# A change to a kernel

A Trainium2 kernel in raw Bass. Each change is traced through the code before it is run; then its result is given, and at the end why.

## The inputs

From the reference program:

~~~python
D_MODEL = 1024
BATCH = 1
SEQ = 256
DEPTH = 1
CHUNK = 64
N_MEM = 256
HEAD_DIM = 64
D_MIX = D_MODEL
FOX_HEADS = D_MIX // 2 // HEAD_DIM
CHK_HEADS = D_MIX // 2 // HEAD_DIM
D_FOX = FOX_HEADS * HEAD_DIM
D_CHK = CHK_HEADS * HEAD_DIM
LEFT_CHUNKS = 8
BAND = (LEFT_CHUNKS + 1) * CHUNK
MAX_REL = 128
N_REL = 2 * MAX_REL + 1
Q_BLOCK = 128
MEM_HEADS = 4
MEM_HEAD_DIM = D_MODEL // MEM_HEADS
D_FF = 4 * D_MODEL
EPS = 1e-6
D_IN = 3 * D_FOX + FOX_HEADS + 3 * D_CHK
GDN_HEAD_K = 128
GDN_HEAD_V = 128
GDN_HEADS = D_MODEL // GDN_HEAD_V
GDN_CONV = 4
GDN_CHUNK = 64
GDN_QK_DIM = GDN_HEADS * GDN_HEAD_K
GDN_V_DIM = GDN_HEADS * GDN_HEAD_V
GDN_CONV_DIM = 2 * GDN_QK_DIM + GDN_V_DIM
ATT_HEAD_DIM = 128
ATT_HEADS = D_MODEL // ATT_HEAD_DIM
ATT_KV_HEADS = 2
ATT_Q_DIM = ATT_HEADS * ATT_HEAD_DIM
ATT_KV_DIM = ATT_KV_HEADS * ATT_HEAD_DIM
IDX_HEADS = 8
IDX_DIM = 64
TOPK_MAX = 256
ROPE_THETA = 500000.0
ROPE_FRACTION = 4
D_FF_2 = 4 * D_MODEL
_drawn_inputs = setup_inputs
def setup_inputs(seed=0):
    out = dict(first_inputs(seed))
    for name, value in second_inputs(seed + 1).items():
        if name != "x":
            out[name + "_2"] = value
    return out
def setup_inputs(seed=0):
    import zlib
    import numpy as np
    out = dict(_drawn_inputs(seed))
    spreads = {}
    factors = {'norm_mix_g_2': 6.238,
     'gdn_norm_g_2': 8.0,
     'q_norm_g_2': 23.12,
     'k_norm_g_2': 22.991,
     'norm_mlp_g_2': 15.334}
    for name, (base, spread) in spreads.items():
        noise = np.random.default_rng([zlib.crc32(name.encode()), seed]).standard_normal(out[name].shape)
        drawn = base * np.exp(spread * noise) if base else spread * noise
        out[name] = __import__('jax').numpy.asarray(drawn.astype(out[name].dtype))
    for name, factor in factors.items():
        out[name] = (out[name] * factor).astype(out[name].dtype)
    return out
~~~

## The kernel

This version passes the check below. Parts that the changes do not touch are left out, as marked.

~~~python
from contextlib import ExitStack
import numpy as np
import concourse.bass as bass
from concourse import mybir
F32 = mybir.dt.float32
F32R = mybir.dt.float32r
ALU = mybir.AluOpType
ACT = mybir.ActivationFunctionType
AX_X = mybir.AxisListType.X
P = 128
S = 256
NT = S // P
# ... lines 13 to 18 stand in the diff
CHUNK, MAX_REL = 64, 128
MH, MD = 4, 256
FF = 4096
GH, GD = 8, 128
AH, AKV, AD = 8, 2, 128
IH, ID = 8, 64
# ... lines 25 to 32 stand in the diff
LEVELS = 7
# ... lines 34 to 51 left out
    for cc, cs, half in ((C_COS, C_SIN, AR), (C_ICOS, C_ISIN, IR)):
# ... lines 53 to 61 left out
V_GAIN, V_NARROW = 0, 8 * KC
# ... lines 63 to 78 left out
def weight_units(w):
    units, of = [], {}
    def rows(name, c0, n, k0, kc):
        return w[name][0, k0 * P:(k0 + kc) * P, c0:c0 + n].rearrange("(c p) n -> p c n", p=P)
    def group(tag, form, name, c0, ncol, kchunks=KC):
        ids = []
        if form == "B":
            for c in range(c0, c0 + ncol, 256):
                ids.append(len(units))
                units.append(dict(form="B", src=rows(name, c, 256, 0, KC), banks=[None]))
        else:
            for c in range(c0, c0 + ncol, 512):
                for k in range(0, kchunks, 4):
# ... lines 92 to 98 stand in the diff
    group("cq", "B", "w_in", O_CQ, 512)
    group("ck", "B", "w_in", O_CK, 512)
    group("cv", "A", "w_in", O_CV, 512)
# ... lines 102 to 110 stand in the diff
    group("aq", "A", "w_in_2", O_AQ, 1024)
    group("qkv", "B", "w_in_2", O_QKV, 3 * D)
    group("z", "A", "w_in_2", O_Z, D)
# ... lines 114 to 125 stand in the diff
            if u["form"] == "A" and bank % 2:
                raise ValueError("pairs of banks are aligned")
# ... lines 128 to 138 left out
    def wait(self, eng, sem, k=1):
        key = (id(eng), id(sem))
        self.seen[key] = self.seen.get(key, 0) + k
        eng.wait_ge(sem, self.seen[key])
def build_program(nc, w, consts, small, rel, out):
    units, of = weight_units(w)
    NU = len(units)
    ctx = ExitStack()
    with ctx:
        def sb(name, shape, dt=F32, at=ctx):
# ... lines 149 to 157 stand in the diff
        xn = sb("xn", [P, NT, D])
        cst = sb("cst", [P, N_CONST])
        sm = sb("sm", [P, N_SMALL])
        gcol = sm[:, V_GAIN:V_NARROW].rearrange("p (j c) -> p j c", c=KC)
# ... lines 162 to 167 left out
        stat = sb("stat", [P, 64])
        rstd = sb("rstd", [P, 64])
# ... lines 170 to 172 left out
        half = sb("half", [P, 32])
        junk = sb("junk", [P, 512])
# ... lines 175 to 188 left out
        mqT = sb("mqT", [P, KC, S], at=r1)
# ... lines 190 to 196 left out
        mem = y
# ... lines 198 to 203 left out
        hid_hi = sb("hid_hi", [P, FF // P, S], F32R, at=r2)
        hid_lo = sb("hid_lo", [P, FF // P, S], F32R, at=r2)
        hid_r = sb("hid_r", [P, 2, 512], at=r2)
        hid_v = sb("hid_v", [P, 2, 512], at=r2)
# ... lines 208 to 260 left out
        acc = [ctx.enter_context(nc.psum_tensor(f"acc{i}", [P, 512], F32)) for i in range(4)]
        aux = [ctx.enter_context(nc.psum_tensor(f"aux{i}", [P, 512], F32)) for i in range(4)]
        w_loaded = [sem(f"w_loaded{i}") for i in range(RAW_SLOTS)]
        w_hi_done, w_lo_done, unit_done = sem("w_hi_done"), sem("w_lo_done"), sem("unit_done")
        tile_done = sem("tile_done")
        acc_free = [sem(f"acc_free{i}") for i in range(4)]
        x_in, id_in, gain_in, mem_in, cst_in, small_in, rel_in, gpost_in = [sem(n) for n in (
            "x_in", "id_in", "gain_in", "mem_in", "cst_in", "small_in", "rel_in", "gpost_in")]
        ss_done, rstd_done, diag_done, nt_tr, nt_hi, nt_lo = [sem(n) for n in (
            "ss_done", "rstd_done", "diag_done", "nt_tr", "nt_hi", "nt_lo")]
        ws_hi_done, ws_lo_done, ws_mm, narrow_copied, narrow_done = [sem(n) for n in (
            "ws_hi_done", "ws_lo_done", "ws_mm", "narrow_copied", "narrow_done")]
        set_done, rel_done = sem("set_done"), sem("rel_done")
# ... lines 274 to 281 stand in the diff
            "set2_done", "ik_done", "rope_i", "iqT_mm", "iqT_copied")]
        idx_mm, idx_relu, idx_acc, aqk_ss, aqk_rms, aqk_scaled, aqk_done, aT_mm, aT_copied = [sem(n) for n in (
            "idx_mm", "idx_relu", "idx_acc", "aqk_ss", "aqk_rms", "aqk_scaled", "aqk_done", "aT_mm", "aT_copied")]
        conv_done, conv2_done, tanh_done, qkv_done = [sem(n) for n in ("conv_done", "conv2_done", "tanh_done", "qkv_done")]
        gate_tanh, tok_mm, tok_copied, tok_sq, tok_ss, tok_rms, tok_done = [sem(n) for n in (
# ... lines 287 to 289 left out
        bt_done, u_done, t_done, y_mm, y_copied, ty_mm, yu_mm = [sem("inv_" + n) for n in (
            "bt", "u", "t", "y_mm", "y_copied", "ty_mm", "yu_mm")]
        r_mm, r_copied, qs_mm, qs_done, o_mm, o_done, o_ss, o_rms, merged_done = [sem("out_" + n) for n in (
            "r_mm", "r_copied", "qs_mm", "qs_done", "o_mm", "o_done", "o_ss", "o_rms", "merged")]
# ... lines 294 to 300 stand in the diff
                act.wait_ge(w_loaded[u % RAW_SLOTS], 16 * (u // RAW_SLOTS + 1))
                if u >= SPLIT_SLOTS:
                    act.wait_ge(unit_done, u - SPLIT_SLOTS + 1)
            cs = slice(0, 2048) if q is None else slice(q * 512, (q + 1) * 512)
            act.activation(w_hi[u % SPLIT_SLOTS][:, cs], w_raw[u % RAW_SLOTS][:, cs], ACT.Copy).then_inc(
                w_hi_done, 4 if q is None else 1)
# ... lines 307 to 313 stand in the diff
            for k in range(KC):
                pe.matmul(o, ws_hi[:, k, cs], h_hi[:, k, :], start=k == 0, stop=False)
# ... lines 316 to 321 left out
        def narrow_tr(pe, n):
            N.wait(pe, narrow_copied)
            for t in range(NT):
                i = pe.transpose(aux[1][:, t * n:(t + 1) * n], narrow[0:n, t * P:(t + 1) * P], cst[0:n, C_ID:C_ID + n])
            i.then_inc(narrow_done, 1)
# ... lines 327 to 333 stand in the diff
                    pe.wait_ge(w_lo_done, 4 * u + (part + 1 if q["form"] == "A" else 2 * part + 2))
            if q["before"] is not None and parts[0] == 0:
# ... lines 336 to 356 stand in the diff
                    cs = slice(kk * 512, (kk + 1) * 512)
                    chunk_ready(k)
                    for t in range(NT):
                        ts = slice(t * P, (t + 1) * P)
# ... lines 361 to 364 left out
            else:
                for part in parts:
# ... lines 367 to 369 left out
                    for k in range(4 * (part % 2), 4 * (part % 2) + 4):
                        cs = slice(k * 256 + m * P, k * 256 + (m + 1) * P)
                        if m == 0:
                            chunk_ready(k)
                        pe.matmul(o, wh[:, cs], hi[:, k, :], start=k == 0, stop=False)
                        pe.matmul(o, wh[:, cs], lo[:, k, :], start=False, stop=False)
# ... lines 376 to 381 stand in the diff
                v -= 1
            return [(b, n + 1) for b, n in zip(q["banks"], units[v]["before"])]
# ... lines 384 to 387 left out
        def nt_act_stats(act, n, src, ready=None):
            for t in range(NT):
                for g in range(2):
                    if ready is not None:
                        ready(g, t)
# ... lines 393 to 420 stand in the diff
        def nt_pe(pe, n, src, banks=range(4)):
            for t in range(NT):
                if GAIN[n] is not None:
                    N.wait(pe, diag_done)
                for j in banks:
                    for kk in range(2):
                        k = 2 * j + kk
                        o, piece = aux[j][:, kk * S + t * P:kk * S + (t + 1) * P], src[:, t, k * P:(k + 1) * P]
# ... lines 429 to 435 left out
        def nt_act(act, n, hi):
            for j in range(4):
                N.wait(act, nt_tr)
                for kk in range(2):
                    k = 2 * j + kk
                    g = 1.0 if GAIN[n] is None else gcol[:, GAIN[n], k:k + 1]
                    act.activation(hi[:, k, :], aux[j][:, kk * S:(kk + 1) * S], ACT.Copy, scale=g).then_inc(nt_hi, 1)
        def nt_dve(dve, n, hi, lo):
            for j in range(4):
                for kk in range(2):
                    k = 2 * j + kk
                    if kk == 0:
                        N.wait(dve, nt_hi, 2)
# ... lines 449 to 454 stand in the diff
        def evac_a(act, u, dsts, scale=1.0):
            act.wait_ge(unit_done, u + 1)
# ... lines 457 to 544 left out
        def dsa_items():
            items = []
            for h in range(AH):
                kv = h // (AH // AKV)
                for t in range(NT):
                    ts, nk = slice(t * P, (t + 1) * P), (t + 1) * P
                    items.append(dict(nk=nk, scale=float(AD) ** -0.5, dv=AD, qk=[(aqT[:, h, ts], akT[:, kv, 0:nk])],
                                      bias=selb[:, t, 0:nk],
                                      v=[av[:, b, kv * AD:(kv + 1) * AD] for b in range(t + 1)],
# ... lines 554 to 610 stand in the diff
        def advance_lo(dve, u, q=None):
            if u + AHEAD < NU:
                unit_lo(dve, u + AHEAD, q)
        EVAC_B = {"fq": (fqT, 0.125), "fk": (fkT, 1.0), "cq": (cqT, 0.125), "ck": (ckT, 1.0), "mk": (mkT, 1.0), "mq": (mqT, 0.0625)}
# ... lines 615 to 618 left out
        def act_group(act, tag):
            for j in range(len(of[tag])):
                advance_hi(act, of[tag][j])
                if j:
                    evacuate(act, tag, j - 1)
            evacuate(act, tag, len(of[tag]) - 1)
        def evacuate(act, tag, j):
            u = of[tag][j]
            if tag in EVAC_B:
                dst, scale = EVAC_B[tag]
                evac_b(act, u, dst[:, 2 * j:2 * j + 2, :], scale)
            elif tag in EVAC_A and units[u]["last"]:
                evac_a(act, u, [EVAC_A[tag][:, t, :] for t in range(NT)])
            elif tag == "mv" and units[u]["last"]:
                g = j // 2
                evac_a(act, u, [mv[:, t, g * 512:(g + 1) * 512] for t in range(NT)])
            elif tag == "iq" and units[u]["last"]:
                evac_a(act, u, [iqk[:, t, 0:IH, :].rearrange("p h d -> p (h d)") for t in range(NT)])
            elif tag == "aq" and units[u]["last"]:
                g = j // 2
                evac_a(act, u, [aqk[:, t, 4 * g:4 * g + 4, :].rearrange("p h d -> p (h d)") for t in range(NT)])
            elif tag == "akv" and units[u]["last"]:
                act.wait_ge(unit_done, u + 1)
                for t in range(NT):
                    b = units[u]["banks"][t]
                    act.activation(aqk[:, t, AH:, :].rearrange("p h d -> p (h d)"), acc[b][:, 0:AKV * AD], ACT.Copy)
                    act.activation(av[:, t, :], acc[b][:, AKV * AD:], ACT.Copy).then_inc(acc_free[b], 1)
# ... lines 646 to 661 left out
        def attention_dve(dve, items, i0, between):
            for i in range(len(items) + 2):
                if i < len(items):
                    at_dve_mask(dve, i0 + i, items[i])
# ... lines 666 to 671 stand in the diff
        g16 = [gate8[:, j, :].rearrange("p (t h) -> p t h", t=NT) for j in range(8)]
        BETA, EG, A_EXP = g16[7], g16[5], gate8[:, 3, 0:8]
        def gates2_act(act):
            N.wait(act, g2_in)
# ... lines 676 to 1177 left out
        def merge_dve(dve, n, g):
# ... lines 1179 to 1184 left out
            dve.drain()
# ... lines 1186 to 1193 stand in the diff
        def wait_added(eng, tag, g, t):
            b, n = released(of[tag][(g + 1) * len(of[tag]) // 2 - 1])[t]
            eng.wait_ge(acc_free[b], n)
# ... lines 1197 to 1203 left out
        def _(sp):
# ... lines 1205 to 1210 left out
            for u in range(NU):
# ... lines 1212 to 1216 left out
                if u == 5:
                    sp.dma_start(relb[:], rel).then_inc(rel_in, 16)
                if u in gpos:
                    name, n = gpos[u]
                    if n:
# ... lines 1222 to 1228 stand in the diff
                for t in range(NT):
                    wait_added(sp, "down", g, t)
                    cs = slice(g * 512, (g + 1) * 512)
                    sp.dma_start(out[t * P:(t + 1) * P, cs], x[:, t, cs]).then_inc(stored, 16)
# ... lines 1233 to 1249 stand in the diff
            aqk_pool(pool)
# ... lines 1251 to 1253 left out
            inv_pool(pool, 0, lambda l: None)
# ... lines 1255 to 1261 stand in the diff
                if g == 0:
# ... lines 1263 to 1300 left out
            act.wait_ge(y_done, len(FOX))
# ... lines 1302 to 1338 stand in the diff
            act_unit(act, "iq", 0)
# ... lines 1340 to 1406 left out
            res_act(act, 1)
# ... lines 1408 to 1424 stand in the diff
        def _(dve):
            dve.memset(half[:], -0.5).then_inc(set_done, 1)
# ... lines 1427 to 1464 left out
            def between(i):
# ... lines 1466 to 1468 left out
                if i == len(FOX) // 2 + 3:
                    nt_dve_diag(dve, "y", 0)
# ... lines 1471 to 1514 stand in the diff
            gates2_dve_in(dve)
# ... lines 1516 to 1585 left out
# ... lines 1586 to 1625 stand in the diff
            mm("fq", fresh=True)
# ... lines 1627 to 1639 left out
            pe.wait_ge(gate_ct, 1)
# ... lines 1641 to 1647 stand in the diff
                if i // 4 < len(MEMU):
# ... lines 1649 to 1653 left out
# ... lines 1654 to 1673 stand in the diff
            mm("iq", 1)
# ... lines 1675 to 1718 left out
# ... lines 1719 to 1729 stand in the diff
# ... lines 1730 to 1744 left out
~~~

## The check

Each version is built for the chip and then run in the instruction-level simulator with its race detector on. The run must end, and the outputs must be finite and agree with the reference within bounds. A version can fail by a data race, a semaphore race, a deadlock, NaN or inf, wrong values, a read of memory that it has not written, or a refusal by the build. The simulator fills memory that was never written with NaN and refuses most reads of bytes that still belong to an earlier tile.

## Change 1, to the kernel above

~~~diff
--- before.py
+++ after.py
@@ -13,6 +13,7 @@
 D = 1024
 KC = D // P
 EPS = 1e-6
+ROOT_D = 1.0 / 32
 NEG = -1e30
 FH, FD = 8, 64
 DFOX = FH * FD
@@ -25,8 +26,8 @@
 TOPK = 64
 ROPE_THETA = 500000.0
 AR, IR = AD // 8, ID // 8
-RAW_SLOTS = 3
-SPLIT_SLOTS = 2
+RAW_SLOTS = 4
+SPLIT_SLOTS = 3
 AHEAD = SPLIT_SLOTS - 1
 C_ID, C_CAUSAL, C_ZERO, C_SEL, C_DMASK = 0, 128, 384, 640, 648
 C_LEVEL = C_DMASK + P
@@ -92,7 +93,7 @@
                     ids.append(len(units))
                     units.append(dict(form="A", src=rows(name, c, 512, k, 4), k0=k, first=k == 0,
                                       last=k == kchunks - 4, banks=[None, None]))
-        of[tag] = ids
+        of[tag] = of.get(tag, []) + ids
     group("fq", "B", "w_in", O_FQ, 512)
     group("fk", "B", "w_in", O_FK, 512)
     group("fv", "A", "w_in", O_FV, 512)
@@ -102,9 +103,11 @@
     group("mk", "B", "w_mk", 0, D)
     group("mv", "A", "w_mv", 0, D)
     group("out", "A", "w_out", 0, D)
-    group("mq", "B", "w_mq", 0, D)
+    group("mq", "A", "w_mq", 0, 512)
+    group("mq", "B", "w_mq", 512, 512)
     group("mo", "A", "w_mo", 0, D)
-    group("ff1", "B", "w_ff1", 0, FF)
+    group("ff1", "A", "w_ff1", 0, 512)
+    group("ff1", "B", "w_ff1", 512, FF - 512)
     group("ff2", "A", "w_ff2", 0, D, FF // P)
     group("akv", "A", "w_in_2", O_AKV, 512)
     group("iq", "A", "w_in_2", O_IQ, 512)
@@ -114,12 +117,9 @@
     group("ga", "A", "w_in_2", O_GA, D)
     group("gb", "A", "w_in_2", O_GB, D)
     group("out2", "A", "w_out_2", 0, D)
-    group("up", "B", "w_mlp_up_2", 0, FF)
+    group("up", "A", "w_mlp_up_2", 0, 512)
+    group("up", "B", "w_mlp_up_2", 512, FF - 512)
     group("down", "A", "w_mlp_down_2", 0, D, FF // P)
-    for u in units:
-        u["tiles"] = False
-    for tag in ("out", "mo", "ff2", "out2", "down"):
-        units[of[tag][-1]]["tiles"] = True
     bank, uses = 0, [0] * 4
     for u in units:
         if u["form"] == "B" or u["first"]:
@@ -149,9 +149,11 @@
             return at.enter_context(nc.sbuf_tensor("s_" + name, shape, dt))
         def sem(name):
             return ctx.enter_context(nc.semaphore(name))
-        w_raw = [sb(f"w_raw{i}", [P, 2048]) for i in range(RAW_SLOTS)]
+        r0 = ExitStack()
+        w_raw = [sb(f"w_raw{i}", [P, 2048], at=r0) for i in range(RAW_SLOTS)]
+        r0.close()
+        w_lo = [sb(f"w_lo{i}", [P, 2048], F32R) for i in range(RAW_SLOTS)]
         w_hi = [sb(f"w_hi{i}", [P, 2048], F32R) for i in range(SPLIT_SLOTS)]
-        w_lo = [sb(f"w_lo{i}", [P, 2048], F32R) for i in range(SPLIT_SLOTS)]
         h_hi = sb("h_hi", [P, KC, S], F32R)
         h_lo = sb("h_lo", [P, KC, S], F32R)
         x = sb("x", [P, NT, D])
@@ -274,8 +276,9 @@
         gate_v, gate_a, gate_tr, gate_ct, sel_done = [sem(n) for n in ("gate_v", "gate_a", "gate_tr", "gate_ct", "sel_done")]
         sc_done, l_done, p_done, pt_done, ptc_done, pv_done, rinv_done, y_done = [sem(n) for n in (
             "sc_done", "l_done", "p_done", "pt_done", "ptc_done", "pv_done", "rinv_done", "y_done")]
-        x_done, relu_done, hid_hi_done, hid_lo_done = [sem(n) for n in (
-            "x_done", "relu_done", "hid_hi_done", "hid_lo_done")]
+        x_done, relu_done, hid_tr, hid_hi_done, hid_lo_done = [sem(n) for n in (
+            "x_done", "relu_done", "hid_tr", "hid_hi_done", "hid_lo_done")]
+        mq_tr, mq_copied = sem("mq_tr"), sem("mq_copied")
         stored = sem("stored")
         g2_in, g2_a, g2_g, g2_tr, g2_ct, g2_sel, g2_tm, g2_eg = [sem("g2_" + n) for n in ("in", "a", "g", "tr", "ct", "sel", "tm", "eg")]
         set2_done, ik_done, rope_i, iqT_mm, iqT_copied = [sem(n) for n in (
@@ -294,7 +297,6 @@
         def ident():
             return cst[:, C_ID:C_ID + P]
         N = Count()
-        SS_AFTER = {"p_out": 16, "p_mo": 24, "p_ff2": 32}
         GAIN = {"mem": 0, "mix": 1, "y": 2, "mpre": 3, "memo": None, "ff": 4, "mix2": 5, "merged": None, "mlp2": 6}
         def unit_hi(act, u, q=None):
             if not q:
@@ -307,7 +309,7 @@
         def unit_lo(dve, u, q=None):
             dve.wait_ge(w_hi_done, 4 * u + (4 if q is None else q + 1))
             cs = slice(0, 2048) if q is None else slice(q * 512, (q + 1) * 512)
-            dve.tensor_tensor(w_lo[u % SPLIT_SLOTS][:, cs], w_raw[u % RAW_SLOTS][:, cs], w_hi[u % SPLIT_SLOTS][:, cs].bitcast(F32),
+            dve.tensor_tensor(w_lo[u % RAW_SLOTS][:, cs], w_raw[u % RAW_SLOTS][:, cs], w_hi[u % SPLIT_SLOTS][:, cs].bitcast(F32),
                               ALU.subtract).then_inc(w_lo_done, 4 if q is None else 1)
         def narrow_mm(pe, c0, n):
             o, cs = aux[0][0:n, 0:S], slice(c0, c0 + n)
@@ -327,7 +329,7 @@
         def unit_mm(pe, u, hi, lo, fresh=None, parts=range(4)):
             def chunk_ready(k):
                 if fresh is not None:
-                    pe.wait_ge(nt_lo, KC * fresh + k + 1)
+                    pe.wait_ge(nt_lo, fresh + k + 1)
             q = units[u]
             def split_ready(part):
                 if q["form"] == "A" or part < 2:
@@ -336,21 +338,8 @@
                 for b, n in zip(q["banks"], q["before"]):
                     if n:
                         pe.wait_ge(acc_free[b], n)
-            wh, wl = w_hi[u % SPLIT_SLOTS], w_lo[u % SPLIT_SLOTS]
-            if q["tiles"]:
-                for t in range(NT):
-                    o, ts = acc[q["banks"][t]][:], slice(t * P, (t + 1) * P)
-                    for kk in range(4):
-                        k, cs = q["k0"] + kk, slice(kk * 512, (kk + 1) * 512)
-                        if t == 0:
-                            split_ready(kk)
-                            chunk_ready(k)
-                        pe.matmul(o, hi[:, k, ts], wh[:, cs], start=False, stop=False)
-                        pe.matmul(o, hi[:, k, ts], wl[:, cs], start=False, stop=False)
-                        i = pe.matmul(o, lo[:, k, ts], wh[:, cs], start=False, stop=kk == 3)
-                    if t == 0:
-                        i.then_inc(tile_done, 1)
-            elif q["form"] == "A":
+            wh, wl = w_hi[u % SPLIT_SLOTS], w_lo[u % RAW_SLOTS]
+            if q["form"] == "A":
                 for kk in parts:
                     split_ready(kk)
                     k = q["k0"] + kk
@@ -376,6 +365,32 @@
                         i = pe.matmul(o, wl[:, cs], hi[:, k, :], start=False, stop=k == KC - 1)
             if parts[-1] == 3:
                 i.then_inc(unit_done, 1)
+        def pair_mm(pe, u, hi, lo, fresh=None, before_t=None):
+            q = units[u]
+            if q["before"] is not None:
+                for b, n in zip(q["banks"], q["before"]):
+                    if n:
+                        pe.wait_ge(acc_free[b], n)
+            for t in range(NT):
+                if before_t is not None:
+                    before_t(t)
+                o, ts = acc[q["banks"][t]][:], slice(t * P, (t + 1) * P)
+                for v in (u, u + 1):
+                    r = units[v]
+                    wh, wl = w_hi[v % SPLIT_SLOTS], w_lo[v % RAW_SLOTS]
+                    for kk in range(4):
+                        k, cs = r["k0"] + kk, slice(kk * 512, (kk + 1) * 512)
+                        if t == 0:
+                            pe.wait_ge(w_lo_done, 4 * v + kk + 1)
+                        if fresh is not None:
+                            pe.wait_ge(nt_lo, fresh + KC * t + k + 1)
+                        pe.matmul(o, hi[:, k, ts], wh[:, cs], start=r["first"] and kk == 0, stop=False)
+                        pe.matmul(o, hi[:, k, ts], wl[:, cs], start=False, stop=False)
+                        i = pe.matmul(o, lo[:, k, ts], wh[:, cs], start=False, stop=r["last"] and kk == 3)
+                    if t == NT - 1:
+                        i.then_inc(unit_done, 1)
+                if t == 0:
+                    i.then_inc(tile_done, 1)
         def released(u):
             q, v = units[u], u
             while units[v]["before"] is None:
@@ -393,28 +408,32 @@
                     square(act, n, g, t, src[:, t, g * 512:(g + 1) * 512])
         def square(act, n, g, t, piece):
             c = 4 * NCOL[n] + 2 * g + t
-            act.activation(junk[:], piece, ACT.Square, accum_out=stat[:, c:c + 1]).then_inc(ss_done, 1)
+            s = 1.0 if n == "y" else ROOT_D
+            act.activation(junk[:], piece, ACT.Square, scale=s, accum_out=stat[:, c:c + 1]).then_inc(ss_done, 1)
             N.wait(act, ss_done)
         NCOL = {"mem": 0, "mix": 1, "y": 2, "mpre": 3, "ff": 4, "mix2": 5, "mlp2": 6, "p_out": 7, "p_mo": 8, "p_ff2": 9}
-        def rstd_pool(pool, n, behind=False):
-            pool.wait_ge(set_done, 1)
-            for t in range(NT):
-                c = 4 * NCOL[n] + t
-                N.wait(pool, ss_done, (3, 1)[t] if behind else 2)
-                pool.tensor_tensor(stat[:, c:c + 1], stat[:, c:c + 1], stat[:, c + 2:c + 3], ALU.add)
-                pool.drain()
-                pool.tensor_scalar(stat[:, c:c + 1], stat[:, c:c + 1], 1.0 / D, EPS, ALU.mult, ALU.add)
-                pool.drain()
-                pool.tensor_tensor(rstd[:, c:c + 1], stat[:, c:c + 1], half[:, 0:1], ALU.pow).then_inc(rstd_done, 1)
+        SQUARES = [(n, g, t) for n in ("mix", "mem") for t in range(NT) for g in range(2)]
+        SQUARES += [("y", g, t) for g in range(2) for t in range(NT)]
+        for post, pre in (("p_out", "mpre"), ("p_mo", "ff"), ("p_ff2", "mix2")):
+            SQUARES += [(post, 0, 0), (post, 0, 1), (post, 1, 0), (pre, 0, 0), (pre, 1, 0), (post, 1, 1), (pre, 0, 1), (pre, 1, 1)]
+        SQUARES += [("mlp2", g, t) for g in range(2) for t in range(NT)]
+        def squares_until(n, g, t):
+            return SQUARES.index((n, g, t)) + 1
+        def rstd_pool(pool, n, t):
+            c = 4 * NCOL[n] + t
+            pool.wait_ge(ss_done, squares_until(n, 1, t))
+            pool.tensor_scalar(stat[:, c:c + 1], stat[:, c:c + 1], stat[:, c + 2:c + 3], EPS, ALU.add, ALU.add)
+            pool.drain()
+            pool.tensor_tensor(rstd[:, c:c + 1], stat[:, c:c + 1], half[:, 0:1], ALU.pow).then_inc(rstd_done, 1)
         def rstd_y_pool(pool, g):
             c = 4 * NCOL["y"] + 2 * g
-            N.wait(pool, ss_done, 2)
+            pool.wait_ge(ss_done, squares_until("y", g, 1))
             pool.tensor_scalar(stat[:, c:c + 2], stat[:, c:c + 2], 1.0 / 512, EPS, ALU.mult, ALU.add)
             pool.drain()
             pool.tensor_tensor(rstd[:, c:c + 2], stat[:, c:c + 2], half[:, 0:2], ALU.pow).then_inc(rstd_done, 2)
         diag = xn[:, 0, 0:512].rearrange("p (j s) -> p j s", j=4)
-        def nt_dve_diag(dve, n, g=0):
-            for t in range(NT):
+        def nt_dve_diag(dve, n, g=0, tiles=range(NT)):
+            for t in tiles:
                 N.wait(dve, rstd_done)
                 c = 4 * NCOL[n] + 2 * g + t
                 dve.tensor_scalar(diag[:, 2 * g + t, :], ident(), rstd[:, c:c + 1], None, ALU.mult).then_inc(diag_done, 1)
@@ -449,6 +468,26 @@
                     g = 1.0 if GAIN[n] is None else gcol[:, GAIN[n], k:k + 1]
                     dve.scalar_tensor_tensor(lo[:, k, :], aux[j][:, kk * S:(kk + 1) * S], g, hi[:, k, :].bitcast(F32),
                                              ALU.mult, ALU.subtract).then_inc(nt_lo, 1)
+        def nt_tile_pe(pe, src, t):
+            N.wait(pe, diag_done)
+            for j in range(4):
+                for kk in range(2):
+                    k = 2 * j + kk
+                    i = pe.matmul(aux[j][:, kk * P:(kk + 1) * P], src[:, t, k * P:(k + 1) * P], diag[:, t, :], start=True, stop=True)
+                i.then_inc(nt_tr, 1)
+        def nt_tile_act(act, n, hi, t, chunks):
+            for k in chunks:
+                if k % 2 == 0:
+                    N.wait(act, nt_tr)
+                act.activation(hi[:, k, t * P:(t + 1) * P], aux[k // 2][:, (k % 2) * P:(k % 2 + 1) * P], ACT.Copy,
+                               scale=gcol[:, GAIN[n], k:k + 1]).then_inc(nt_hi, 1)
+        def nt_tile_dve(dve, n, hi, lo, t, chunks):
+            for k in chunks:
+                if k % 2 == 0:
+                    N.wait(dve, nt_hi, 2)
+                ts = slice(t * P, (t + 1) * P)
+                dve.scalar_tensor_tensor(lo[:, k, ts], aux[k // 2][:, (k % 2) * P:(k % 2 + 1) * P], gcol[:, GAIN[n], k:k + 1],
+                                         hi[:, k, ts].bitcast(F32), ALU.mult, ALU.subtract).then_inc(nt_lo, 1)
         def evac_b(act, u, dst, scale=1.0):
             act.wait_ge(unit_done, u + 1)
             act.activation(dst, acc[units[u]["banks"][0]][:], ACT.Copy, scale=scale).then_inc(acc_free[units[u]["banks"][0]], 1)
@@ -554,57 +593,136 @@
                                       out=xn[:, t, h * AD:(h + 1) * AD]))
             return items
         DSA = dsa_items()
-        TILE_FIRST = ["out", "mo", "ff2", "out2", "down"]
+        PAIRS = [of[tag][j] for tag, j in (("out", -2), ("mq", 0), ("mo", -2), ("ff1", 0), ("ff2", -2), ("akv", 0), ("out2", -2),
+                                           ("up", 0), ("down", -2))]
+        def wait_tile(eng, u, t):
+            if t == 0:
+                eng.wait_ge(tile_done, PAIRS.index(u) + 1)
+            else:
+                eng.wait_ge(unit_done, u + 2)
         def half_unit(tag, g):
             return of[tag][(g + 1) * len(of[tag]) // 2 - 1]
         def wait_piece(eng, tag, g, t):
-            if g == 1 and t == 0:
-                eng.wait_ge(tile_done, TILE_FIRST.index(tag) + 1)
+            if g == 1:
+                wait_tile(eng, of[tag][-2], t)
             else:
                 eng.wait_ge(unit_done, half_unit(tag, g) + 1)
-        def post_stats(act, n, tag, g):
-            for t in range(NT):
+        def post_stats(act, n, tag, g, tiles=range(NT)):
+            for t in tiles:
                 wait_piece(act, tag, g, t)
                 square(act, n, g, t, acc[units[half_unit(tag, g)]["banks"][t]][:])
         def post_gain(dve, n, tag, n_load, g, t):
             dve.wait_ge(gpost_in, 16 * n_load)
             wait_piece(dve, tag, g, t)
-            dve.wait_ge(ss_done, SS_AFTER[n] - 3 + 2 * g + t)
+            dve.wait_ge(ss_done, squares_until(n, g, t))
             b, cs = units[half_unit(tag, g)]["banks"][t], slice(g * 512, (g + 1) * 512)
             dve.tensor_tensor(xn[:, t, cs], acc[b][:], gpost[:, cs], ALU.mult).then_inc(acc_free[b], 1)
-        def post_add(dve, n, tag, n_load):
-            for t in range(NT):
-                post_gain(dve, n, tag, n_load, 1, t)
-                N.wait(dve, rstd_done)
-                dve.drain()
+        def post_add(dve, n, t):
+            N.wait(dve, rstd_done)
+            dve.drain()
+            for g in range(2):
+                c, cs = 4 * NCOL[n] + t, slice(g * 512, (g + 1) * 512)
+                dve.scalar_tensor_tensor(x[:, t, cs], xn[:, t, cs], rstd[:, c:c + 1], x[:, t, cs],
+                                         ALU.mult, ALU.add).then_inc(x_done, 1)
+        def turn_act(act, tag, post, pre, hi):
+            last = of[tag][-1]
+            for u in of[tag][:-2]:
+                advance_hi(act, u)
+            post_stats(act, post, tag, 0)
+            advance_hi(act, last - 1)
+            for t in range(NT):
+                post_stats(act, post, tag, 1, [t])
+                if t:
+                    nt_tile_act(act, pre, hi, 0, range(4))
+                    for q in (2, 3):
+                        advance_hi(act, last, q)
+                    nt_tile_act(act, pre, hi, 0, range(4, KC))
                 for g in range(2):
-                    c, cs = 4 * NCOL[n] + t, slice(g * 512, (g + 1) * 512)
-                    dve.scalar_tensor_tensor(x[:, t, cs], xn[:, t, cs], rstd[:, c:c + 1], x[:, t, cs],
-                                             ALU.mult, ALU.add).then_inc(x_done, 1)
+                    N.wait(act, x_done)
+                    square(act, pre, g, t, x[:, t, g * 512:(g + 1) * 512])
+                if t == 0:
+                    for q in (0, 1):
+                        advance_hi(act, last, q)
+            nt_tile_act(act, pre, hi, 1, range(KC))
+        def turn_dve(dve, tag, post, pre, n_load, hi, lo):
+            last = of[tag][-1]
+            for u in of[tag][:-2]:
+                advance_lo(dve, u)
+            for t in range(NT):
+                post_gain(dve, post, tag, n_load, 0, t)
+            advance_lo(dve, last - 1)
+            post_gain(dve, post, tag, n_load, 1, 0)
+            post_add(dve, post, 0)
+            nt_dve_diag(dve, pre, 0, [0])
+            for q in (0, 1):
+                advance_lo(dve, last, q)
+            post_gain(dve, post, tag, n_load, 1, 1)
+            nt_tile_dve(dve, pre, hi, lo, 0, range(4))
+            post_add(dve, post, 1)
+            for q in (2, 3):
+                advance_lo(dve, last, q)
+            nt_tile_dve(dve, pre, hi, lo, 0, range(4, KC))
+            nt_dve_diag(dve, pre, 0, [1])
+            nt_tile_dve(dve, pre, hi, lo, 1, range(KC))
         def wait_read(eng, u):
             for b, n in released(u):
                 eng.wait_ge(acc_free[b], n)
         HB = {"ff1": 0, "up": 16}
+        def hid_bank(tag, j):
+            return acc[units[of[tag][j]]["banks"][0]] if j >= NT else acc[units[of[tag][0]]["banks"][j]]
         def hid_act_relu(act, tag, j):
             u = of[tag][j]
-            act.wait_ge(unit_done, u + 1)
-            if j >= 2:
+            if j < NT:
+                wait_tile(act, of[tag][0], j)
+            else:
+                act.wait_ge(unit_done, u + 1)
                 wait_read(act, u - 2)
-            act.activation(hid_r[:, j % 2, :], acc[units[u]["banks"][0]][:], ACT.Relu).then_inc(relu_done, 1)
+            act.activation(hid_r[:, j % 2, :], hid_bank(tag, j)[:], ACT.Relu).then_inc(relu_done, 1)
         def hid_dve_sq(dve, tag, j):
-            u = of[tag][j]
             N.wait(dve, relu_done)
             if j >= 2:
                 dve.wait_ge(hid_lo_done, HB[tag] + j - 1)
-            b = units[u]["banks"][0]
-            dve.scalar_tensor_tensor(hid_v[:, j % 2, :], acc[b][:], 0.0, hid_r[:, j % 2, :], ALU.max, ALU.mult).then_inc(acc_free[b], 1)
+            b = units[of[tag][j]]["banks"][0] if j >= NT else units[of[tag][0]]["banks"][j]
+            dve.scalar_tensor_tensor(hid_v[:, j % 2, :], hid_bank(tag, j)[:], 0.0, hid_r[:, j % 2, :], ALU.max, ALU.mult).then_inc(acc_free[b], 1)
+        def hid_tr_pe(pe, tag):
+            for t in range(NT):
+                b, n = released(of[tag][0])[t]
+                pe.wait_ge(acc_free[b], n)
+                for c in range(4):
+                    i = pe.transpose(aux[t][:, c * P:(c + 1) * P], hid_v[:, t, c * P:(c + 1) * P], ident())
+                i.then_inc(hid_tr, 1)
         def hid_act_hi(act, tag, j):
-            wait_read(act, of[tag][j])
-            act.activation(hid_hi[:, 2 * j:2 * j + 2, :], hid_v[:, j % 2, :], ACT.Copy).then_inc(hid_hi_done, 1)
+            if j < NT:
+                N.wait(act, hid_tr)
+                act.activation(hid_hi[:, 0:4, j * P:(j + 1) * P], aux[j][:].rearrange("p (c s) -> p c s", c=4), ACT.Copy).then_inc(hid_hi_done, 1)
+            else:
+                wait_read(act, of[tag][j])
+                act.activation(hid_hi[:, 2 * j:2 * j + 2, :], hid_v[:, j % 2, :], ACT.Copy).then_inc(hid_hi_done, 1)
         def hid_dve_lo(dve, tag, j):
             N.wait(dve, hid_hi_done)
-            dve.tensor_tensor(hid_lo[:, 2 * j:2 * j + 2, :], hid_v[:, j % 2, :], hid_hi[:, 2 * j:2 * j + 2, :].bitcast(F32),
-                              ALU.subtract).then_inc(hid_lo_done, 1)
+            if j < NT:
+                ts = slice(j * P, (j + 1) * P)
+                dve.tensor_tensor(hid_lo[:, 0:4, ts], aux[j][:].rearrange("p (c s) -> p c s", c=4), hid_hi[:, 0:4, ts].bitcast(F32),
+                                  ALU.subtract).then_inc(hid_lo_done, 1)
+            else:
+                dve.tensor_tensor(hid_lo[:, 2 * j:2 * j + 2, :], hid_v[:, j % 2, :], hid_hi[:, 2 * j:2 * j + 2, :].bitcast(F32),
+                                  ALU.subtract).then_inc(hid_lo_done, 1)
+        def hidden_act(act, tag):
+            for j in range(16 + 2):
+                if 1 <= j <= 16:
+                    hid_act_relu(act, tag, j - 1)
+                if j < 16:
+                    advance_hi(act, of[tag][j])
+                if j >= 2:
+                    hid_act_hi(act, tag, j - 2)
+        def hidden_dve(dve, tag):
+            for j in range(16 + 2):
+                if 1 <= j <= 16:
+                    hid_dve_sq(dve, tag, j - 1)
+                if j < 16:
+                    advance_lo(dve, of[tag][j])
+                if j >= 2:
+                    hid_dve_lo(dve, tag, j - 2)
         def advance_hi(act, u, q=None):
             if u + AHEAD < NU:
                 unit_hi(act, u + AHEAD, q)
@@ -666,6 +784,23 @@
                 if i >= 2:
                     at_dve_copy(dve, i0 + i - 2, items[i - 2])
                 between(i)
+        mq_tok = y[:, :, 0:512]
+        def mq_act_tile(act, t):
+            u = of["mq"][0]
+            wait_tile(act, u, t)
+            b = units[u]["banks"][t]
+            act.activation(mq_tok[:, t, :], acc[b][:], ACT.Copy, scale=0.0625).then_inc(acc_free[b], 1)
+        def mq_pe_tr(pe):
+            for t in range(NT):
+                b, n = released(of["mq"][0])[t]
+                pe.wait_ge(acc_free[b], n)
+                for c in range(4):
+                    i = pe.transpose(aux[t][:, c * P:(c + 1) * P], mq_tok[:, t, c * P:(c + 1) * P], ident())
+                i.then_inc(mq_tr, 1)
+        def mq_act_tr(act):
+            for t in range(NT):
+                act.wait_ge(mq_tr, t + 1)
+                act.activation(mqT[:, 0:4, t * P:(t + 1) * P], aux[t][:].rearrange("p (c s) -> p c s", c=4), ACT.Copy).then_inc(mq_copied, 1)
         MEMU = [("mk", j) for j in range(4)] + [("mv", j) for j in range(4)]
         def both(ap, n=NT):
             return ap.unsqueeze(1).broadcast_to([ap.shape[0], n] + list(ap.shape[1:]))
@@ -1186,8 +1321,8 @@
             cs = slice(g * 512, (g + 1) * 512)
             dve.scalar_tensor_tensor(xn[:, n, cs], xn[:, n, cs], 0.5, vb[:, n, 4 * g:4 * g + 4, :].rearrange("p h d -> p (h d)"),
                                      ALU.mult, ALU.add).then_inc(merged_done, 1)
-        def plain_add(dve, tag, g):
-            for t in range(NT):
+        def plain_add(dve, tag, g, tiles=range(NT)):
+            for t in tiles:
                 wait_piece(dve, tag, g, t)
                 b, cs = units[half_unit(tag, g)]["banks"][t], slice(g * 512, (g + 1) * 512)
                 dve.tensor_tensor(x[:, t, cs], x[:, t, cs], acc[b][:], ALU.add).then_inc(acc_free[b], 1)
@@ -1222,7 +1357,7 @@
                         sp.wait_ge(x_done, n)
                     sp.dma_start(gpost[:], w[name].broadcast_to([P, D])).then_inc(gpost_in, 16)
                 if u >= RAW_SLOTS:
-                    sp.wait_ge(w_lo_done, 4 * (u - RAW_SLOTS + 1))
+                    sp.wait_ge(unit_done, u - RAW_SLOTS + 1)
                 dst = w_raw[u % RAW_SLOTS][:].rearrange("p (c n) -> p c n", c=units[u]["src"].shape[1])
                 sp.dma_start(dst, units[u]["src"]).then_inc(w_loaded[u % RAW_SLOTS], 16)
             for g in range(2):
@@ -1233,17 +1368,20 @@
             sp.wait_ge(stored, 16 * 2 * NT)
         @block.gpsimd
         def _(pool):
-            rstd_pool(pool, "mix")
-            rstd_pool(pool, "mem")
+            pool.wait_ge(set_done, 1)
+            for n in ("mix", "mem"):
+                for t in range(NT):
+                    rstd_pool(pool, n, t)
             pool.wait_ge(gate_ct, 4)
             pool.wait_ge(cst_in, 16)
             pool.tensor_tensor(sel_l[:], sel_a[:].unsqueeze(1).broadcast_to([104, 8, S]),
                                cst[0:104, C_SEL:C_SEL + 8].unsqueeze(2).broadcast_to([104, 8, S]), ALU.mult).then_inc(sel_done, 1)
             rstd_y_pool(pool, 0)
             rstd_y_pool(pool, 1)
-            for n in ("p_out", "mpre", "p_mo", "ff", "p_ff2"):
-                rstd_pool(pool, n, behind=n.startswith("p_"))
-            rstd_pool(pool, "mix2")
+            for post, pre in (("p_out", "mpre"), ("p_mo", "ff"), ("p_ff2", "mix2")):
+                for t in range(NT):
+                    rstd_pool(pool, post, t)
+                    rstd_pool(pool, pre, t)
             gates2_pool(pool)
             conv_pool(pool, 0)
             conv_pool(pool, 1)
@@ -1255,7 +1393,8 @@
             inv_pool(pool, 1, lambda l: merge_pool(pool, 0, l - 3) if l in (3, 4) else None)
             merge_pool(pool, 1, 0)
             merge_pool(pool, 1, 1)
-            rstd_pool(pool, "mlp2")
+            for t in range(NT):
+                rstd_pool(pool, "mlp2", t)
         @block.scalar
         def _(act):
             def x_piece(g, t):
@@ -1302,37 +1441,21 @@
             for t in range(NT):
                 square(act, "y", 1, t, y[:, t, 512:D])
             nt_act(act, "y", h_hi)
-            for u in of["out"]:
-                if u == of["out"][-1]:
-                    post_stats(act, "p_out", "out", 0)
-                advance_hi(act, u)
-            post_stats(act, "p_out", "out", 1)
-            nt_act_stats(act, "mpre", x, lambda g, t: N.wait(act, x_done))
-            nt_act(act, "mpre", h_hi)
-            act_group(act, "mq")
+            turn_act(act, "out", "p_out", "mpre", h_hi)
+            advance_hi(act, of["mq"][0])
+            mq_act_tile(act, 0)
+            advance_hi(act, of["mq"][1])
+            mq_act_tile(act, 1)
+            advance_hi(act, of["mq"][2])
+            mq_act_tr(act)
+            evacuate(act, "mq", 2)
+            advance_hi(act, of["mq"][3])
+            evacuate(act, "mq", 3)
             attention_act(act, MEM, I_MEM, lambda i: None)
             nt_act(act, "memo", h_hi)
-            for u in of["mo"]:
-                if u == of["mo"][-1]:
-                    post_stats(act, "p_mo", "mo", 0)
-                advance_hi(act, u)
-            post_stats(act, "p_mo", "mo", 1)
-            nt_act_stats(act, "ff", x, lambda g, t: N.wait(act, x_done))
-            nt_act(act, "ff", h_hi)
-            for j in range(16 + 2):
-                if j < 16:
-                    advance_hi(act, of["ff1"][j])
-                if 1 <= j <= 16:
-                    hid_act_relu(act, "ff1", j - 1)
-                if j >= 2:
-                    hid_act_hi(act, "ff1", j - 2)
-            for u in of["ff2"]:
-                if u == of["ff2"][-1]:
-                    post_stats(act, "p_ff2", "ff2", 0)
-                advance_hi(act, u)
-            post_stats(act, "p_ff2", "ff2", 1)
-            nt_act_stats(act, "mix2", x, lambda g, t: N.wait(act, x_done))
-            nt_act(act, "mix2", h_hi)
+            turn_act(act, "mo", "p_mo", "ff", h_hi)
+            hidden_act(act, "ff1")
+            turn_act(act, "ff2", "p_ff2", "mix2", h_hi)
             act_unit(act, "akv", 0)
             act_unit(act, "akv", 1)
             narrow_act(act, 88)
@@ -1408,17 +1531,22 @@
             for g in range(2):
                 merge_act(act, 1, g)
             nt_act(act, "merged", h_hi)
-            for u in of["out2"]:
+            for u in of["out2"][:-1]:
                 advance_hi(act, u)
-            nt_act_stats(act, "mlp2", x, lambda g, t: wait_added(act, "out2", g, t))
-            nt_act(act, "mlp2", h_hi)
-            for j in range(16 + 2):
-                if j < 16:
-                    advance_hi(act, of["up"][j])
-                if 1 <= j <= 16:
-                    hid_act_relu(act, "up", j - 1)
-                if j >= 2:
-                    hid_act_hi(act, "up", j - 2)
+            for t in range(NT):
+                wait_added(act, "out2", 0, t)
+                square(act, "mlp2", 0, t, x[:, t, 0:512])
+            wait_added(act, "out2", 1, 0)
+            square(act, "mlp2", 1, 0, x[:, 0, 512:D])
+            for q in (0, 1):
+                advance_hi(act, of["out2"][-1], q)
+            wait_added(act, "out2", 1, 1)
+            square(act, "mlp2", 1, 1, x[:, 1, 512:D])
+            nt_tile_act(act, "mlp2", h_hi, 0, range(KC))
+            for q in (2, 3):
+                advance_hi(act, of["out2"][-1], q)
+            nt_tile_act(act, "mlp2", h_hi, 1, range(KC))
+            hidden_act(act, "up")
             for u in of["down"]:
                 advance_hi(act, u)
         @block.vector
@@ -1471,44 +1599,17 @@
             attention_dve(dve, FOX, 0, between)
             nt_dve_diag(dve, "y", 1)
             nt_dve(dve, "y", h_hi, h_lo)
-            for u in of["out"]:
-                if u == of["out"][-1]:
-                    for t in range(NT):
-                        post_gain(dve, "p_out", "out", 1, 0, t)
-                advance_lo(dve, u)
-            post_add(dve, "p_out", "out", 1)
-            nt_dve_diag(dve, "mpre")
-            nt_dve(dve, "mpre", h_hi, h_lo)
+            turn_dve(dve, "out", "p_out", "mpre", 1, h_hi, h_lo)
             for u in of["mq"]:
                 advance_lo(dve, u)
             attention_dve(dve, MEM, I_MEM, lambda i: None)
             nt_dve(dve, "memo", h_hi, h_lo)
-            for u in of["mo"]:
-                if u == of["mo"][-1]:
-                    for t in range(NT):
-                        post_gain(dve, "p_mo", "mo", 2, 0, t)
-                advance_lo(dve, u)
-            post_add(dve, "p_mo", "mo", 2)
-            nt_dve_diag(dve, "ff")
-            nt_dve(dve, "ff", h_hi, h_lo)
-            for j in range(16 + 2):
-                if j < 16:
-                    advance_lo(dve, of["ff1"][j])
-                if 1 <= j <= 16:
-                    hid_dve_sq(dve, "ff1", j - 1)
-                if j >= 2:
-                    hid_dve_lo(dve, "ff1", j - 2)
-            for u in of["ff2"]:
-                if u == of["ff2"][-1]:
-                    for t in range(NT):
-                        post_gain(dve, "p_ff2", "ff2", 3, 0, t)
-                advance_lo(dve, u)
-            post_add(dve, "p_ff2", "ff2", 3)
+            turn_dve(dve, "mo", "p_mo", "ff", 2, h_hi, h_lo)
+            hidden_dve(dve, "ff1")
+            turn_dve(dve, "ff2", "p_ff2", "mix2", 3, h_hi, h_lo)
             dve.memset(cin[:, :, :, 0:3], 0.0)
             dve.tensor_scalar(conv_h[:], sm[:, V_CONV:].rearrange("p (c k) -> p c k", k=4), 0.5, None, ALU.mult)
             dve.tensor_scalar(gq4[:], ghead[:, 2, :], 0.25, None, ALU.mult).then_inc(set2_done, 1)
-            nt_dve_diag(dve, "mix2")
-            nt_dve(dve, "mix2", h_hi, h_lo)
             advance_lo(dve, of["akv"][0])
             advance_lo(dve, of["akv"][1])
             advance_lo(dve, of["iq"][0])
@@ -1586,40 +1687,51 @@
             for g in range(2):
                 merge_dve(dve, 1, g)
             nt_dve(dve, "merged", h_hi, h_lo)
-            for u in of["out2"]:
-                if u == of["out2"][-1]:
-                    plain_add(dve, "out2", 0)
+            for u in of["out2"][:-2]:
                 advance_lo(dve, u)
-            plain_add(dve, "out2", 1)
-            nt_dve_diag(dve, "mlp2")
-            nt_dve(dve, "mlp2", h_hi, h_lo)
-            for j in range(16 + 2):
-                if j < 16:
-                    advance_lo(dve, of["up"][j])
-                if 1 <= j <= 16:
-                    hid_dve_sq(dve, "up", j - 1)
-                if j >= 2:
-                    hid_dve_lo(dve, "up", j - 2)
-            for u in of["down"]:
-                if u == of["down"][-1]:
-                    plain_add(dve, "down", 0)
+            plain_add(dve, "out2", 0)
+            advance_lo(dve, of["out2"][-2])
+            plain_add(dve, "out2", 1, [0])
+            nt_dve_diag(dve, "mlp2", 0, [0])
+            for q in (0, 1):
+                advance_lo(dve, of["out2"][-1], q)
+            plain_add(dve, "out2", 1, [1])
+            nt_tile_dve(dve, "mlp2", h_hi, h_lo, 0, range(4))
+            nt_dve_diag(dve, "mlp2", 0, [1])
+            nt_tile_dve(dve, "mlp2", h_hi, h_lo, 0, range(4, KC))
+            for q in (2, 3):
+                advance_lo(dve, of["out2"][-1], q)
+            nt_tile_dve(dve, "mlp2", h_hi, h_lo, 1, range(KC))
+            hidden_dve(dve, "up")
+            for u in of["down"][:-1]:
                 advance_lo(dve, u)
+            plain_add(dve, "down", 0)
+            advance_lo(dve, of["down"][-1])
             plain_add(dve, "down", 1)
         @block.tensor
         def _(pe):
-            nt_count = [0]
+            normed = [0]
             def nt(n, src):
                 nt_pe(pe, n, src)
-                nt_count[0] += 1
+                normed[0] += KC
             def mm(tag, *js, hi=h_hi, lo=h_lo, fresh=False, parts=range(4)):
                 for j in js or range(len(of[tag])):
                     first = fresh and j < (2 if units[of[tag][j]]["form"] == "A" else 1)
-                    unit_mm(pe, of[tag][j], hi, lo, nt_count[0] - 1 if first else None, parts)
-            def hidden_mm(tag, base):
-                for j in range(len(of[tag])):
+                    unit_mm(pe, of[tag][j], hi, lo, normed[0] - KC if first else None, parts)
+            def hidden_mm(tag):
+                for j in range(len(of[tag]) - 2):
                     if j < len(of[tag]) // 2:
-                        pe.wait_ge(hid_lo_done, base + 2 * j + 2)
+                        pe.wait_ge(hid_lo_done, HB["ff1" if tag == "ff2" else "up"] + 2 * j + 2)
                     mm(tag, j, hi=hid_hi, lo=hid_lo)
+                pair_mm(pe, of[tag][-2], hid_hi, hid_lo)
+            def head_mm(tag):
+                pair_mm(pe, of[tag][0], h_hi, h_lo, normed[0], lambda t: nt_tile_pe(pe, x, t))
+                normed[0] += NT * KC
+            def hidden_head(tag):
+                head_mm(tag)
+                mm(tag, 2)
+                hid_tr_pe(pe, tag)
+                mm(tag, *range(3, len(of[tag])))
             pe.wait_ge(x_in, 16 * NT)
             pe.wait_ge(id_in, 16)
             nt("mix", x)
@@ -1641,7 +1753,7 @@
             pe.wait_ge(mem_in, 16)
             nt("mem", mem)
             mm("cv")
-            pe.wait_ge(nt_lo, KC * nt_count[0])
+            pe.wait_ge(nt_lo, normed[0])
             pe.wait_ge(sel_done, 1)
             pe.wait_ge(cst_in, 16)
             def between(i):
@@ -1654,20 +1766,23 @@
             nt_pe(pe, "y", y, (0, 1))
             pe.wait_ge(y_done, len(FOX))
             nt_pe(pe, "y", y, (2, 3))
-            nt_count[0] += 1
-            mm("out", fresh=True)
-            nt("mpre", x)
-            mm("mq", fresh=True)
+            normed[0] += KC
+            mm("out", 0, 1, fresh=True)
+            pair_mm(pe, of["out"][-2], h_hi, h_lo)
+            head_mm("mq")
+            mm("mq", 2)
+            mq_pe_tr(pe)
+            mm("mq", 3)
             wait_copied(pe, "mq")
+            pe.wait_ge(mq_copied, NT)
             attention_pe(pe, MEM, I_MEM, lambda i: None)
             pe.wait_ge(y_done, len(FOX) + len(MEM))
             nt("memo", y)
-            mm("mo", fresh=True)
-            nt("ff", x)
-            mm("ff1", fresh=True)
-            hidden_mm("ff2", 0)
-            nt("mix2", x)
-            mm("akv", fresh=True)
+            mm("mo", 0, 1, fresh=True)
+            pair_mm(pe, of["mo"][-2], h_hi, h_lo)
+            hidden_head("ff1")
+            hidden_mm("ff2")
+            head_mm("akv")
             narrow_mm(pe, 8, 88)
             mm("iq", 0)
             narrow_tr(pe, 88)
@@ -1719,11 +1834,11 @@
             for g in range(2):
                 pe.wait_ge(merged_done, NT + g + 1)
                 nt_pe(pe, "merged", xn, (2 * g, 2 * g + 1))
-            nt_count[0] += 1
-            mm("out2", fresh=True)
-            nt("mlp2", x)
-            mm("up", fresh=True)
-            hidden_mm("down", 16)
+            normed[0] += KC
+            mm("out2", 0, 1, fresh=True)
+            pair_mm(pe, of["out2"][-2], h_hi, h_lo)
+            hidden_head("up")
+            hidden_mm("down")
 _STREAMED = ["x", "mem", "w_in", "w_mk", "w_mv", "w_out", "w_mq", "w_mo", "w_ff1", "w_ff2", "g_mix_post", "g_mem_post",
              "g_ff_post", "w_in_2", "w_out_2", "w_mlp_up_2", "w_mlp_down_2"]
 def kernel(**inputs):
~~~

### Trace

1. Hunks in order.
- `ROOT_D = 1/32`; `RAW_SLOTS` 4, `SPLIT_SLOTS` 3, so `AHEAD` is 2.
- `of[tag]` appends; "mq", "ff1", "up" begin with two form-A units; the `tiles` flag goes.
- `w_raw` is allocated in `r0`, `r0.close()`, then `w_lo` (4 slots, F32R), then `w_hi` (3 slots).
- New semaphores `hid_tr`, `mq_tr`, `mq_copied`; `SS_AFTER` goes.
- `unit_lo`, `unit_mm`: `w_lo[u % RAW_SLOTS]`; the `nt_lo` count becomes `fresh + k + 1`.
- `pair_mm`: two units, tile by tile; `tile_done`, `unit_done`, `acc`.
- `square` scale, `SQUARES`, per-tile `rstd_pool` with `stat[:, c + 2:c + 3]` as scalar.
- `nt_tile_pe/act/dve`: `aux[0..3]`, `diag`, `h_hi`, `h_lo`.
- `PAIRS`, `wait_tile`, `turn_act`, `turn_dve`, hidden helpers with transposes into `aux[t]`.
- `mq_tok` in `y`, `mqT`; `plain_add` per tile.
- The SP load waits on `unit_done`; the four engine programs are reordered.

2. Space and aliasing. One slot is 2048 × 4 = 8 KiB. Before: 3 + 2 + 2 = 7 slots. After: `w_lo` takes the bytes that `r0` freed, 4 + 3 = 7 slots, 56 KiB. `unit_lo` then subtracts in place at equal offsets. The DMA writes `w_raw` each round, and `unit_lo` writes `w_lo[s]` before the PE reads it under that name. `w_raw` is used after its context has closed; how the builder and simulator treat that, the Trainium skill does not say.

3. Slot reuse. Load u waits `unit_done >= u - 3`, so unit u−4, same slot, has finished its matmuls, which waited `w_lo_done`. `unit_hi(u)` waits `unit_done >= u - 2`: unit u−3 is done with that `w_hi` slot. In `pair_mm(u)` unit u signals only at t=1, so `advance_hi(last - 1)` waits unit u−1 and `advance_hi(last, 0)` waits for unit u at t=1, which needs only splits u and u+1. No cycle forms.

4. Counts. `turn_act` issues squares as (post,0,0), (post,0,1), (post,1,0), (pre,0,0), (pre,1,0), (post,1,1), (pre,0,1), (pre,1,1), equal to `SQUARES`. `rstd_done` order on Pool is post0, pre0, post1, pre1; the DVE consumes `post_add` 0, diag 0, `post_add` 1, diag 1. The scale gives (x/32)² = x²/1024 = x²/D. `PAIRS` lists out, mq, mo, ff1, ff2, akv, out2, up, down, the PE order. Each `nt_tile_dve` pass gives 8 `nt_lo`, and `normed` adds 16. All agree. `mq` has 2 + 2 units and `ff1` 2 + 14 = 16, so `HB` stands.

5. `aux` between tiles. `nt_tile_pe(t=1)` overwrites `aux[0..3]` columns 0:256, which tile 0's `nt_tile_dve` reads. The PE waited `nt_lo >= fresh + 8` before its last t=0 matmuls, so those reads are complete. ACT and DVE share a bank only after `N.wait(dve, nt_hi, 2)`. For `hid_tr_pe` and `mq_pe_tr`, `nt_lo >= fresh + 16` precedes them in `pair_mm`. Closed.

6. `diag` against `xn`. `diag` is `xn[:, 0, 0:512]`. In `turn_dve`, diag 0 writes columns 0:128 after `post_add(0)` read them at g=0. The writer waits `rstd_done` for pre0, which follows ACT's square, which waited `x_done` of both halves. The wait chain covers it. Diag 1 follows the same chain.

7. Waits in `hid_act_relu`. Old: `wait_read(act, u - 2)` for j ≥ 2, freeing `hid_r[:, j % 2]`. New j=2: u−2 is `of[0]`, `released` gives both banks, covering `hid_dve_sq` 0 and 1. For j=3, u−2 is `of[1]`, which walks back to `of[0]`. For j=4 it is unit 2's bank. `hid_dve_sq(2)` rewrites `hid_v[:, 0]` after `hid_lo_done >= 1`, which follows `hid_tr` for t=0. The transposes have read it by then.

8. Deadlock in the hidden head. ACT order: adv0, relu0, adv1, relu1, adv2, hi0, relu2. DVE: lo0, sq0, lo1, sq1, lo2, `hid_dve_lo(0)`. PE `mm(tag, 2)` needs the split of unit 2, made by adv0/lo0, which needs `unit_done` for the previous group only. Adv1 waits for unit `of[0]` at t=1, available without it. `hid_tr_pe` needs sq0 and sq1, both earlier than `hid_dve_lo(0)`. In `turn_act`, `nt_tile_act` tile 0 comes before the squares of t=1; the PE reaches `nt_tile_pe(0)` after diag 0, issued already. Progress holds.

9. The `mlp2` DVE order differs from `turn_dve`: diag 1 stands between the two halves of tile 0's `nt_tile_dve`:
`nt_tile_dve(..., 0, range(4))`, `nt_dve_diag(dve, "mlp2", 0, [1])`, `nt_tile_dve(..., 0, range(4, KC))`.
Diag 1 waits rstd for t=1, which needs square (1,1); ACT issues it before `nt_tile_act`, after `plain_add(out2, 1, [1])`. No cycle. The write goes to `diag[:, 1]`, columns 128:256, while the PE reads `diag[:, 0]`: disjoint. The earlier readers of `xn` ("merged") are covered through `nt_hi`.

10. `h_hi` overwrite. `nt_tile_act(pre, tile 0)` writes `h_hi[:, k, 0:128]` while the earlier pair may read `h_hi`. The write waits `nt_tr`, incremented by matmuls later in PE order; the Trainium skill, TensorE: Matmul & The Clock Gate, states matmuls end in program order. The write lands after the pair. `h_lo` follows through `nt_hi`. The head pair's t=0 matmuls read columns 0:128 while tile 1 writes 128:256.

11. Moved DVE setup. `memset(cin...)`, `conv_h`, `gq4` now come after the mix2 normalisation, later than before, so `ff2`'s reads of the `r2` region are already over. `set2_done` waiters are left out.

12. `mq_tok` is `y[:, :, 0:512]`. ACT writes it after `tile_done`, so after the PE's "y" reads; ACT's own earlier squares of `y` were self-waited. The PE transposes wait `acc_free`, incremented by the writing copy. MEM attention later writes `y` after PE work that follows `mq_copied >= 2`, and that wait also frees `aux[0]`, `aux[1]`. `mqT[:, 0:4]` comes from `mq_act_tr`, 4:8 from `evacuate` with j=2, 3. Both are scaled 0.0625. `wait_copied` is left out.

13. Stat reuse and operands. Pool reads `stat[c]` and pointer `stat[c + 2]` after square (n,1,t), which follows (n,0,t) in every order. Both are SBUF fp32 from partition 0; the pointer scalar in `rstd_pool` is new and no printed line refuses it. Transposes read F32 into F32 PSUM within one bank. PSUM readers: `post_gain` waits the square of the same bank; `hid_dve_sq` waits `relu_done`. Bank alignment: mq's pair comes first, at an even bank, and B counts stay even (2, 14).

14. "akv": the PE uses a pair, while ACT's `act_unit` lines are left out; `evacuate` waits `unit_done >= u + 1` on the last unit, reached at the pair's end. `act_unit(akv, 0)` splits akv+2, needing ff2's last unit, already done.

15. Weighing. No printed line yields a race, a count mismatch or a cycle. The riskiest new access is the reload of `w_raw` over bytes that the PE reads as `w_lo`; `sp.wait_ge(unit_done, u - RAW_SLOTS + 1)` closes it. The open risks are the treatment of the aliased names, the F32R aliasing, and left-out users of `aux`. The forecast is a pass.

Verdict before the run: it passes the check (chance of passing: 57 in 100).

### Result

The version passed the check. It also gave the right result on a Trainium2 chip.

## Why change 1 passed

A near version failed with a data race:

~~~text
PsumBankConflict: PSUM bank conflict (core 0): DVE READ(aux0) and the earlier Activation READ(aux0) both use PSUM bank 4, partitions 0-31, and nothing orders them: the earlier instruction is Activation instruction #185 and engine DVE is only synchronized with Activation instructions through #182.
Prior Instruction I-1109 : ACT Activation out=[dt.float32r@s_h_hi_set+768:[[2048, 128], [1, 128]]] in=[dt.float32@aux0_set+384:[[512, 128], [1, 128]], 0, dt.float32@s_sm_set+27:[[1336, 128], [1, 1]], 0] func=ActivationFunctionType.Copy  update:S[nt_hi]++1
[cut]
~~~

From that version to this one:

~~~diff
--- before.py
+++ after.py
@@ -471,20 +471,21 @@
         def nt_tile_pe(pe, src, t):
             N.wait(pe, diag_done)
-            for j in range(2):
-                for kk in range(4):
-                    k = 4 * j + kk
-                    i = pe.matmul(aux[2 * t + j][:, kk * P:(kk + 1) * P], src[:, t, k * P:(k + 1) * P], diag[:, t, :], start=True, stop=True)
+            for j in range(4):
+                for kk in range(2):
+                    k = 2 * j + kk
+                    i = pe.matmul(aux[j][:, kk * P:(kk + 1) * P], src[:, t, k * P:(k + 1) * P], diag[:, t, :], start=True, stop=True)
                 i.then_inc(nt_tr, 1)
         def nt_tile_act(act, n, hi, t, chunks):
             for k in chunks:
-                if k % 4 == 0:
+                if k % 2 == 0:
                     N.wait(act, nt_tr)
-                act.activation(hi[:, k, t * P:(t + 1) * P], aux[2 * t + k // 4][:, (k % 4) * P:(k % 4 + 1) * P], ACT.Copy,
+                act.activation(hi[:, k, t * P:(t + 1) * P], aux[k // 2][:, (k % 2) * P:(k % 2 + 1) * P], ACT.Copy,
                                scale=gcol[:, GAIN[n], k:k + 1]).then_inc(nt_hi, 1)
         def nt_tile_dve(dve, n, hi, lo, t, chunks):
             for k in chunks:
-                N.wait(dve, nt_hi)
+                if k % 2 == 0:
+                    N.wait(dve, nt_hi, 2)
                 ts = slice(t * P, (t + 1) * P)
-                dve.scalar_tensor_tensor(lo[:, k, ts], aux[2 * t + k // 4][:, (k % 4) * P:(k % 4 + 1) * P], gcol[:, GAIN[n], k:k + 1],
+                dve.scalar_tensor_tensor(lo[:, k, ts], aux[k // 2][:, (k % 2) * P:(k % 2 + 1) * P], gcol[:, GAIN[n], k:k + 1],
                                          hi[:, k, ts].bitcast(F32), ALU.mult, ALU.subtract).then_inc(nt_lo, 1)
         def evac_b(act, u, dst, scale=1.0):
~~~

The new per-tile normalisation has ACT and DVE both reading the same PSUM tiles, `aux[0..3]`. The Trainium skill, PSUM — Partial Sum Buffer, states that two engines on one bank and quadrant at once raise a collision, reads against reads and disjoint columns included. The message applies the same rule.

Here each bank holds two chunks: `aux[k // 2][:, (k % 2) * P:(k % 2 + 1) * P]`. The DVE line `if k % 2 == 0: N.wait(dve, nt_hi, 2)` waits for both ACT copies out of that bank before its first read. The older `nt_dve` has the same two-count wait for its two chunks per bank.

The near version packed four chunks into a bank and waited one count per chunk: `N.wait(dve, nt_hi)`. The DVE read of chunk 0 was then ordered only after ACT's chunk 0, while ACT still read chunks 1 to 3 of `aux0`. The message agrees: the ACT read is at `aux0_set+384` (3 × 128, chunk 3), instruction #185, and DVE is synchronized only through #182, three copies earlier.

Both tiles now share the four banks. The wait `nt_lo >= fresh + KC * t + k + 1` in `pair_mm` reaches `fresh + 8` before `nt_tile_pe` of tile 1 overwrites them.

The trace in hindsight. Step 5 decided it: it named `N.wait(dve, nt_hi, 2)` and the `fresh + 8` wait, though step 15 ranked the `w_raw` reload as riskier.

Step 8 is false in one clause, that in `turn_act` tile 0's `nt_tile_act` comes before the squares of t=1: `post_stats(act, post, tag, 1, [t])` issues the square (post,1,1) first, and only the `pre` squares of t=1 follow. That square waits only for the end of the pair, so the step's conclusion holds.

The result settles the doubt of step 2 (`w_raw` used after `r0.close()`, aliased with `w_lo`) and of step 13 (pointer scalar on Pool). Steps 11, 12 and 14 rested on left-out lines (`set2_done` waiters, `wait_copied`, `act_unit`); step 2 assumed that `w_lo` takes the freed bytes.

To carry over. When a change repacks several chunks into one PSUM bank that ACT and DVE both read, count the chunks per bank and check that the second engine's wait covers all of the first engine's reads of that bank, not only its own chunk.
